# A change to a kernel

A Trainium2 kernel in raw Bass. Each change is traced through the code before it is run; then its result is given, and at the end why.

## The inputs

From the reference program:

~~~python
D_MODEL = 1024
BATCH = 1
SEQ = 1024
DEPTH = 1
DEC_BATCH = 8
DEC_SEQ = 4
PAST_LEN = 4096
PAGE_SIZE = 128
HEAD_DIM = 64
N_HEADS_A = 8
N_KV_A = 4
GQA_GROUP = N_HEADS_A // N_KV_A
N_HEADS_B = 8
DILATED_BRANCHES = ((128, 1), (512, 4), (2048, 16))
MAX_WINDOW = 2048
Q_BLOCK = 128
D_FF = 2816
CONV_W = 3
PLE_DIM = 256
RMS_EPS = 1e-6
NEG_INF = -1e30
ATTN_SCALE = HEAD_DIM ** -0.5
WIDTH_A_Q = N_HEADS_A * HEAD_DIM
WIDTH_A_KV = N_KV_A * HEAD_DIM
WIDTH_B = N_HEADS_B * HEAD_DIM
D_MIX = WIDTH_A_Q + WIDTH_B
D_IN = WIDTH_A_Q + 2 * WIDTH_A_KV + N_HEADS_A + 3 * WIDTH_B
SPLIT_POINTS = (WIDTH_A_Q,
                WIDTH_A_Q + WIDTH_A_KV,
                WIDTH_A_Q + 2 * WIDTH_A_KV,
                WIDTH_A_Q + 2 * WIDTH_A_KV + N_HEADS_A,
                WIDTH_A_Q + 2 * WIDTH_A_KV + N_HEADS_A + WIDTH_B,
                WIDTH_A_Q + 2 * WIDTH_A_KV + N_HEADS_A + 2 * WIDTH_B)
kernel_name = 'hymba_fox_dilated_convffn_step'
def setup_inputs(seed: int = 0) -> dict:
    key = jax.random.key(seed)
    ks = iter(jax.random.split(key, 40))
    nrm = lambda shape, scale: scale * jax.random.normal(next(ks), shape, jnp.float32)
    gain = lambda: 1.0 + nrm((DEPTH, D_MODEL), 0.1)
    n_pages = PAST_LEN // PAGE_SIZE
    n_pool = (DEC_BATCH * n_pages * 5) // 4
    win_len = min(MAX_WINDOW, PAST_LEN)
    perm = jax.random.permutation(next(ks), n_pool)
    page_table = perm[:DEC_BATCH * n_pages].reshape(DEC_BATCH, n_pages).astype(jnp.int32)
    return {
        'x_prompt': nrm((BATCH, SEQ, D_MODEL), 1.0),
        'x_sample': nrm((DEC_BATCH, DEC_SEQ, D_MODEL), 1.0),
        'p_prompt': nrm((DEPTH, BATCH, SEQ, PLE_DIM), 1.0),
        'p_sample': nrm((DEPTH, DEC_BATCH, DEC_SEQ, PLE_DIM), 1.0),
        'cache_fox_k': nrm((DEPTH, n_pool, PAGE_SIZE, N_KV_A, HEAD_DIM), 1.0),
        'cache_fox_v': nrm((DEPTH, n_pool, PAGE_SIZE, N_KV_A, HEAD_DIM), 1.0),
        'cache_fox_logf': jax.nn.log_sigmoid(2.5 + nrm((DEPTH, n_pool, PAGE_SIZE, N_HEADS_A), 1.0)),
        'cache_win_k': nrm((DEPTH, DEC_BATCH, win_len, N_HEADS_B, HEAD_DIM), 1.0),
        'cache_win_v': nrm((DEPTH, DEC_BATCH, win_len, N_HEADS_B, HEAD_DIM), 1.0),
        'state_conv': nrm((DEPTH, DEC_BATCH, CONV_W - 1, 2 * D_FF), 1.0),
        'page_table': page_table,
        'g_attn_pre': gain(),
        'w_in': nrm((DEPTH, D_MODEL, D_IN), D_MODEL ** -0.5),
        'b_forget': jax.random.uniform(next(ks), (DEPTH, N_HEADS_A), jnp.float32, 1.0, 4.0),
        'w_out': nrm((DEPTH, D_MIX, D_MODEL), D_MIX ** -0.5),
        'g_attn_post': gain(),
        'g_ffn_pre': gain(),
        'w_up': nrm((DEPTH, D_MODEL, 2 * D_FF), D_MODEL ** -0.5),
        'conv_w': nrm((DEPTH, CONV_W, 2 * D_FF), CONV_W ** -0.5),
        'conv_b': nrm((DEPTH, 2 * D_FF), 0.01),
        'w_down': nrm((DEPTH, D_FF, D_MODEL), D_FF ** -0.5),
        'g_ffn_post': gain(),
        'g_ple': gain(),
        'w_ple_gate': nrm((DEPTH, D_MODEL, D_MODEL), D_MODEL ** -0.5),
        'w_ple': nrm((DEPTH, PLE_DIM, D_MODEL), PLE_DIM ** -0.5),
    }
def setup_inputs(seed=0):
    import zlib
    import numpy as np
    out = dict(_drawn_inputs(seed))
    spreads = {}
    factors = {'conv_b': 7.087, 'g_ple': 4.817}
    for name, (base, spread) in spreads.items():
        noise = np.random.default_rng([zlib.crc32(name.encode()), seed]).standard_normal(out[name].shape)
        drawn = base * np.exp(spread * noise) if base else spread * noise
        out[name] = __import__('jax').numpy.asarray(drawn.astype(out[name].dtype))
    for name, factor in factors.items():
        out[name] = (out[name] * factor).astype(out[name].dtype)
    return out
~~~

## The kernel

This version passes the check below. Parts that the changes do not touch are left out, as marked.

~~~python
import numpy as np
import concourse.bass as bass
from concourse import mybir
from contextlib import ExitStack
F32 = mybir.dt.float32
F32R = mybir.dt.float32r
BF16 = mybir.dt.bfloat16
I32 = mybir.dt.int32
ALU = mybir.AluOpType
ACT = mybir.ActivationFunctionType
AX = mybir.AxisListType
ds = bass.ds
D_MODEL = 1024
SEQ = 1024
DEC_BATCH = 8
DEC_SEQ = 4
PAST_LEN = 4096
PAGE = 128
HEAD = 64
HEADS_A = 8
KV_A = 4
GROUP_A = HEADS_A // KV_A
HEADS_B = 8
# ... lines 24 to 27 left out
SCALE = HEAD ** -0.5
NEG = -1e30
N_PAGES = PAST_LEN // PAGE
P = 128
N_NEW = DEC_BATCH * DEC_SEQ
TOK = SEQ + N_NEW
KT = D_MODEL // P
TILES = [(t * P, P) for t in range(SEQ // P)] + [(SEQ, N_NEW)]
NT = len(TILES)
NPT = SEQ // P
CH = 512
LOGF_COL = 2 * CH
CHUNK_COLS = [0, CH, LOGF_COL + HEADS_A, LOGF_COL + HEADS_A + CH, LOGF_COL + HEADS_A + 2 * CH]
NC = len(CHUNK_COLS)
# ... lines 42 to 47 stand in the diff
    with ExitStack() as ctx:
        sb = lambda n, s, t=F32: ctx.enter_context(nc.sbuf_tensor(n, s, t))
        pb = lambda n, s, t=F32: ctx.enter_context(nc.psum_tensor(n, s, t))
        sem = lambda n: nc.alloc_semaphore(n)
        x_in = sb("p_x_in", [P, 2, D_MODEL])
        gain = sb("p_gain", [P, D_MODEL])
# ... lines 54 to 85 left out
        normed = sem("p_normed")
# ... lines 87 to 103 left out
        def evacuated(eng, c, t):
            if t % 2 == 0:
                eng.wait_ge(z_act, len(act_tiles) * c + t // 2 + 1)
            else:
                eng.wait_ge(z_dve, len(dve_tiles) * c + t // 2 + 1)
# ... lines 109 to 127 left out
        with nc.Block() as block:
            @block.sync
            def _(sp):
                def load_x(t):
                    t0, n = TILES[t]
                    if t >= 2:
                        sp.wait_ge(normed, t - 1)
# ... lines 135 to 150 left out
                for c in range(NC):
                    for t in range(NT):
# ... lines 153 to 155 left out
                        for c0, cols, rows in destinations(c, t):
                            sp.dma_start(rows, z_out[:TILES[t][1], t % 3, c0:c0 + cols]).then_inc(stored[t % 3], 16)
# ... lines 158 to 174 left out
            def _(act):
# ... lines 176 to 186 left out
                def square_tile(t):
                    n = TILES[t][1]
                    act.wait_ge(x_loaded[t % 2], 16 * (t // 2 + 1))
                    nc.scalar.activation(square[:n, :], x_in[:n, t % 2, :], ACT.Square,
                                         accum_out=mean_sq[:n, t:t + 1]).then_inc(squared, 1)
# ... lines 192 to 223 left out
            def _(dve):
# ... lines 225 to 279 left out
                bias = b_f[:, None, :].broadcast_to([P, NT, HEADS_A])
# ... lines 281 to 290 left out
            def _(pe):
                def transpose_tile(t):
                    n = TILES[t][1]
                    pe.wait_ge(normed, t + 1)
# ... lines 295 to 323 left out
def build_tables(nc, d, sh):
    with ExitStack() as ctx:
        sb = lambda n, s, t=F32: ctx.enter_context(nc.sbuf_tensor(n, s, t))
        sem = lambda n: nc.alloc_semaphore(n)
# ... lines 328 to 341 left out
        with nc.Block() as block:
            @block.gpsimd
            def _(pool):
                nc.gpsimd.iota(dist_i[:, :], pattern=[[-1, SEQ]], base=SEQ - P, channel_multiplier=1).then_inc(pool_step, 1)
                nc.gpsimd.memset(sh["ones"][:, :], 1.0).then_inc(pool_step, 1)
                nc.gpsimd.memset(sh["ident_bf"][:, :], 0.0).then_inc(pool_step, 1)
                nc.gpsimd.memset(sh["mask_bf"][:, :], 0.0).then_inc(pool_step, 1)
# ... lines 349 to 356 left out
            def _(pe):
# ... lines 358 to 360 left out
                nc.tensor.matmul(p_totals[:, :, :], sh["ones"][:, :], lf, start=True, stop=True).then_inc(sums_ready, 1)
            @block.vector
            def _(dve):
                steps = [0]
                def chained(ins):
                    steps[0] += 1
                    ins.then_inc(dve_step, 1)
                    dve.wait_ge(dve_step, steps[0])
                dve.wait_ge(pool_step, 1)
                chained(nc.vector.tensor_copy(sh["dist"][:, :], dist_i[:, :]))
                chained(nc.vector.tensor_scalar(count[:, :], sh["dist"][:, :], 128.0, None, ALU.is_le))
                for n, reach in ((3, 512.0), (15, 2048.0)):
                    chained(nc.vector.tensor_scalar(bits_i[:, :], dist_i[:, :], n, None, ALU.bitwise_and))
                    chained(nc.vector.tensor_scalar(near[:, :], bits_i[:, :], 0.0, None, ALU.is_equal))
                    chained(nc.vector.scalar_tensor_tensor(out=term[:, :], in0=sh["dist"][:, :], scalar=reach,
                                                           in1=near[:, :], op0=ALU.is_le, op1=ALU.mult))
                    chained(nc.vector.tensor_tensor(count[:, :], count[:, :], term[:, :], ALU.add))
                chained(nc.vector.scalar_tensor_tensor(out=count[:, :], in0=sh["dist"][:, :], scalar=0.0,
                                                       in1=count[:, :], op0=ALU.is_ge, op1=ALU.mult))
                chained(nc.vector.tensor_scalar(near[:, :], count[:, :], 1.0, None, ALU.max))
                dve.wait_ge(act_step, 1)
                chained(nc.vector.tensor_scalar(term[:, :], count[:, :], 0.0, NEG, ALU.is_equal, ALU.mult))
                chained(nc.vector.tensor_tensor(sh["log_count"][:, :], near[:, :], term[:, :], ALU.add))
                for h in range(HEADS_B):
                    last = nc.vector.memset(sh["neg_slope"][:, h:h + 1], -2.0 ** (-8.0 * (h + 1) / HEADS_B))
# ... lines 386 to 391 left out
                chained(nc.vector.tensor_tensor_scan(flat(sums), flat(carry), flat(totals), 0.0, ALU.mult, ALU.add))
                chained(nc.vector.tensor_tensor(totals[:, :, :], totals[:, :, :], sums[:, :, :], ALU.subtract))
                chained(nc.vector.tensor_tensor(sh["neg_c"][:, :, :], totals[:, :, :], p_within[:, :, :], ALU.subtract))
            @block.scalar
            def _(act):
                act.wait_ge(dve_step, 12)
                nc.scalar.activation(near[:, :], near[:, :], ACT.Ln).then_inc(act_step, 1)
def prompt_attention(nc, d, sh, kind):
    NK = 1 if kind == "A" else 2
# ... lines 401 to 406 stand in the diff
        n_ = kind.lower() + "_"
        sb = lambda n, s, t=F32: ctx.enter_context(nc.sbuf_tensor(n_ + n, s, t))
        pb = lambda n, s, t=F32: ctx.enter_context(nc.psum_tensor(n_ + n, s, t))
# ... lines 410 to 424 stand in the diff
        denom = sb("denom", [P, 4])
        recip = sb("recip", [P, 4])
# ... lines 427 to 475 stand in the diff
                kv = ("fk_p", "fv_p") if kind == "A" else ("wk_p", "wv_p")
                for i in range(PAIRS):
                    if i >= 1:
                        sp.wait_ge(high_ready, 2 * i)
                        sp.wait_ge(low_ready, 2 * i)
                    sp.dma_start(q_raw[:, :, :, :].rearrange("p t h e -> p t (h e)"),
                                 d["q_scratch"][0:SEQ, col0 + i * P:col0 + (i + 1) * P]
                                 .rearrange("(t p) e -> p t e", p=P)).then_inc(q_loaded, 16)
# ... lines 484 to 668 stand in the diff
    SEQS = DEC_BATCH // GROUPS
    RUNS = GROUPS * HEADS_A * SEQS
    with ExitStack() as ctx:
        sb = lambda n, s, t=F32: ctx.enter_context(nc.sbuf_tensor("c_" + n, s, t))
        pb = lambda n, s, t=F32: ctx.enter_context(nc.psum_tensor("c_" + n, s, t))
        sem = lambda n: nc.alloc_semaphore("c_" + n)
# ... lines 675 to 688 left out
        dist = sb("dist", [P, WIN_ROWS, HEADS_B, DEC_SEQ])
# ... lines 690 to 700 left out
        with nc.Block() as block:
# ... lines 702 to 775 left out
            def _(dve):
                steps = [0]
                def chained(ins):
                    steps[0] += 1
                    ins.then_inc(dve_step, 1)
# ... lines 781 to 841 left out
def sample_attention(nc, d, sh, kind):
    A = kind == "A"
    ROWS = N_PAGES // 2 if A else WIN_ROWS
    KEYSETS = N_PAGES if A else WIN_ROWS
    PAIRS = KV_A // 2 if A else HEADS_B // 2
    G = GROUP_A if A else 1
    QC = 2 * G * DEC_SEQ
    QN = PAIRS * QC
    KW = PAIRS * P
    HALVES = KW // HALF
    col0 = 0 if A else CH
    TURNS = DEC_BATCH // 2
    with ExitStack() as ctx:
        n_ = "d" + kind.lower() + "_"
        sb = lambda n, s, t=F32: ctx.enter_context(nc.sbuf_tensor(n_ + n, s, t))
        pb = lambda n, s, t=F32: ctx.enter_context(nc.psum_tensor(n_ + n, s, t))
        sem = lambda n: nc.alloc_semaphore(n_ + n)
        K_RING = ROWS if A else 2 * ROWS
        k_in = sb("k_in", [P, K_RING, CH])
        v_in = sb("v_in", [P, 2, KEYSETS, HALVES, HALF + 1])
        k_t = sb("k_t", [P, 2, CH])
# ... lines 863 to 869 left out
        probs = sb("probs", [P, 2, KEYSETS + 1, QN])
        part_max = sb("part_max", [P, 2, QN])
        all_max = sb("all_max", [P, 2, QN])
        recip = sb("recip", [QN, 2, HALVES])
        out_all = sb("out_all", [QN, DEC_BATCH, HALVES, HALF])
        p_scores = pb("p_scores", [P, 2, KEYSETS * QN if A else CH])
        p_turn = pb("p_turn", [P, 2, CH])
# ... lines 877 to 879 left out
        BATCH = ROWS // 4 if A else ROWS
        k_loaded = [sem(f"k_loaded{s}") for s in range(K_RING // BATCH)]
        v_loaded = [sem(f"v_loaded{s}") for s in range(2)]
        set_pe, set_dve = sem("set_pe"), sem("set_dve")
        turned = sem("turned")
        turn_act, turn_dve = sem("turn_act"), sem("turn_dve")
        scored = sem("scored")
        biased = sem("biased")
# ... lines 888 to 890 left out
        exped = sem("exped")
        ones_ready = sem("ones_ready")
        weighed = sem("weighed")
        recip_ready = sem("recip_ready")
        out_ready = sem("out_ready")
        spare = sem("spare")
# ... lines 897 to 901 left out
        def load_pages(eng, i, b, cache):
            keys = cache == "cache_fox_k"
            for r0 in range(0, ROWS, BATCH):
# ... lines 905 to 914 left out
                for e in range(2 * BATCH):
                    row, half = n + e // 2, e % 2
                    dst = k_in[:, row % K_RING, half * KW:(half + 1) * KW] if keys else v_in[:, b, row % ROWS * 2 + half, 0, 0:HALF]
                    done = k_loaded[n % K_RING // BATCH] if keys else v_loaded[b]
                    src = d[cache][0].rearrange("n s h e -> n s (h e)")[ds(ids[e], 1)].rearrange("o s e -> (o s) e")
                    eng.dma_start(dst, src).then_inc(done, 16)
        def load_window(eng, i, b, cache):
# ... lines 922 to 927 left out
            src = d[cache][0].rearrange("b s h e -> b s (h e)")[ds(2 * i + b, 1)].rearrange("o s e -> (o s) e")
# ... lines 929 to 944 left out
        with nc.Block() as block:
            @block.sync
            def _(sp):
# ... lines 948 to 963 left out
                for h in range(QN // DEC_SEQ):
                    f, c0 = divmod(h // G * HEAD, HALF)
# ... lines 966 to 987 left out
            def _(pe):
# ... lines 989 to 1001 left out
                with pe.Fori(0, TURNS) as i:
                    def turn(n):
                        b, r = divmod(n, ROWS)
                        if r % BATCH == 0:
                            uses = 2 * ROWS // K_RING
                            pe.wait_ge(k_loaded[n % K_RING // BATCH], K_LOADS * (uses * i + n // K_RING + 1))
                        pe.wait_ge(turn_act if n % 2 == 0 else turn_dve, ROWS * i + n // 2 + 1)
                        for j in range(4):
                            last = nc.tensor.transpose(p_turn[:, n % 2, j * P:(j + 1) * P],
                                                       k_in[:, n % K_RING, j * P:(j + 1) * P], sh["ident"][:, :])
                        last.then_inc(turned, 1)
                    def score(n):
                        b, r = divmod(n, ROWS)
                        pe.wait_ge(turn_act if n % 2 == 0 else turn_dve, ROWS * i + n // 2 + 2)
                        for j in range(4):
                            pair, keys = block_of(r, j)
                            c0 = keys * QN + pair * QC
                            nc.tensor.matmul(p_scores[:, b, c0:c0 + QC], k_t[:, n % 2, j * P:(j + 1) * P],
                                             q_blocks[:, ds(2 * i + b, 1), pair, :], start=True, stop=True)
# ... lines 1021 to 1046 left out
            def _(act):
                act.sem_inc(turn_act, 1)
                with act.Fori(0, TURNS) as i:
                    def evacuate(n):
                        act.wait_ge(turned, K_RING + 2 * ROWS * i + n + 1)
                        nc.scalar.copy(k_t[:, n % 2, :], p_turn[:, n % 2, :]).then_inc(turn_act, 1)
                    def exp(b):
                        act.wait_ge(shifted, 2 * i + b + 1)
                        act.wait_ge(weighed, 2 * i + b + 1)
                        nc.scalar.activation(probs[:, b], logits[:, b], ACT.Exp).then_inc(exped, 1)
# ... lines 1057 to 1063 left out
            def _(dve):
# ... lines 1065 to 1071 left out
                copies = 0
                for kv in range(2 * PAIRS):
                    pair, kh = divmod(kv, 2)
                    for g in range(G):
                        tile, row = (kv, g * HEAD) if A else (pair, kh * HEAD)
                        src = p_turn[row:row + HEAD, 0, tile * N_NEW:(tile + 1) * N_NEW]\
# ... lines 1078 to 1086 left out
                    def evacuate(n):
                        dve.wait_ge(turned, K_RING + 2 * ROWS * i + n + 1)
                        nc.vector.tensor_copy(k_t[:, n % 2, :], p_turn[:, n % 2, :]).then_inc(turn_dve, 1)
# ... lines 1090 to 1114 left out
                    def normalise(b):
                        dve.wait_ge(weighed, 2 + 2 * i + b + 1)
                        for f, p_out in enumerate(p_outs):
                            last = nc.vector.reciprocal(recip[:, b, f:f + 1], p_out[:QN, b, 64 + HALF:64 + HALF + 1])
                        last.then_inc(recip_ready, 1)
                        dve.wait_ge(recip_ready, 2 * i + b + 1)
                        for f, p_out in enumerate(p_outs):
                            last = nc.vector.tensor_scalar(
                                out_all[:, ds(2 * i + b, 1), f, :].rearrange("p o e -> p (o e)"),
                                p_out[:QN, b, 64:64 + HALF], recip[:, b, f:f + 1], None, ALU.mult)
                        last.then_inc(out_ready, 1)
# ... lines 1126 to 1148 left out
        sb = lambda n, s, t=F32: ctx.enter_context(nc.sbuf_tensor("o_" + n, s, t))
        pb = lambda n, s, t=F32: ctx.enter_context(nc.psum_tensor("o_" + n, s, t))
        sem = lambda n: nc.alloc_semaphore("o_" + n)
# ... lines 1152 to 1162 left out
        p_turn = pb("p_turn", [P, 2, D_MODEL])
# ... lines 1164 to 1169 left out
        turned, turn_read = sem("turned"), sem("turn_read")
# ... lines 1171 to 1245 left out
                        nc.tensor.transpose(p_sum[:, 0:4 * KT], gains_in[:, :], sh["ident"][:4 * KT, :4 * KT])
# ... lines 1247 to 1256 left out
                    nc.tensor.matmul(p_sum[:, 0:PIECE], sh["ones"][:, :], sum_sq[:, q, :],
                                     start=True, stop=True).then_inc(sum_done, 1)
# ... lines 1259 to 1310 left out
                    nc.vector.tensor_tensor(mix_lo[:, k, :], sh["rows_t"][:, k, :], mix_hi[:, k, :].bitcast(F32),
                                            ALU.subtract).then_inc(mix_lo_ready, 1)
# ... lines 1313 to 1336 left out
        sb = lambda n, s, t=F32: ctx.enter_context(nc.sbuf_tensor("f_" + n, s, t))
        pb = lambda n, s, t=F32: ctx.enter_context(nc.psum_tensor("f_" + n, s, t))
        sem = lambda n: nc.alloc_semaphore("f_" + n)
# ... lines 1340 to 1352 left out
        before = sb("before", [P, UT, 2 + STATE])
# ... lines 1354 to 1357 left out
        p_turn = pb("p_turn", [P, CH])
# ... lines 1359 to 1378 left out
        turned, turn_read, cleared = sem("turned"), sem("turn_read"), sem("cleared")
        spare = sem("spare")
# ... lines 1381 to 1496 left out
                    nc.tensor.matmul(p_sum[:, 0:PIECE], sh["ones"][:, :], sum_sq[:, :], start=True, stop=True)\
# ... lines 1498 to 1647 left out
                def normalise(p):
                    def low(k):
                        dve.wait_ge(xn_hi_ready, KT * p + k + 1)
                        nc.vector.tensor_tensor(xn_lo[:, k, :], xn[:, k % 2, :], xn_hi[:, k, :].bitcast(F32),
                                                ALU.subtract).then_inc(xn_lo_ready, 1)
                    for k in range(KT):
                        if k >= 2:
                            dve.wait_ge(xn_lo_ready, KT * p + k - 1)
                        nc.vector.scalar_tensor_tensor(out=xn[:, k % 2, :], in0=x_t[:, k, p * PIECE:(p + 1) * PIECE],
                                                       scalar=gains[:, 1, k:k + 1], in1=rstd[:, :],
                                                       op0=ALU.mult, op1=ALU.mult).then_inc(xn_ready, 1)
                        if k >= 1:
                            low(k - 1)
                    low(KT - 1)
# ... lines 1662 to 1733 left out
        sb = lambda n, s, t=F32: ctx.enter_context(nc.sbuf_tensor("g_" + n, s, t))
        pb = lambda n, s, t=F32: ctx.enter_context(nc.psum_tensor("g_" + n, s, t))
        sem = lambda n: nc.alloc_semaphore("g_" + n)
# ... lines 1737 to 1760 left out
        turned, out_act, out_dve = sem("turned"), sem("out_act"), sem("out_dve")
# ... lines 1762 to 1817 left out
                    nc.tensor.matmul(p_sum[:, 0:PIECE], sh["ones"][:, :], sum_sq[:, q, :], start=True, stop=True)\
# ... lines 1819 to 1942 left out
        sh = tensors(ctx, {"ident": ([P, P],), "ones": ([P, P],), "logf": ([P, NT, HEADS_A],)})
        first = nc.snapshot_sems()
        norm_and_project(nc, d, sh)
        sh |= tensors(ctx, {"rows_t": ([P, KT, TOK],), "gains": ([P, 4, KT],), "taps": ([P, 4, UT],), "eps": ([P, 1],)})
# ... lines 1947 to 1951 left out
                sh |= tensors(prompt, {"dist": ([P, SEQ],), "log_count": ([P, SEQ],), "neg_c": ([P, HEADS_A, NPT],)})
# ... lines 1953 to 2018 left out
~~~

## The check

Each version is built for the chip and then run in the instruction-level simulator with its race detector on. The run must end, and the outputs must be finite and agree with the reference within bounds. A version can fail by a data race, a semaphore race, a deadlock, NaN or inf, wrong values, a read of memory that it has not written, or a refusal by the build. The simulator fills memory that was never written with NaN and refuses most reads of bytes that still belong to an earlier tile. The race detector takes semaphore waits and drains, with what follows from them, as order. Queue order serves between TensorE's matmuls and transposes, except in the row-tile case below; on another engine it does not order a compute instruction's write after an earlier compute instruction's read, whatever the distance. It also counts as data races, when nothing orders them, two engines on one PSUM bank and 32-partition quadrant, reads included; two matmuls from different row tiles of one tiling mode into one bank and quadrant; and two Pool instructions in which different Q7 cores both read or both write the same 16 partitions, the cores being counted from each operand's start partition. A wait on an engine's compute instruction covers its earlier compute instructions. Most reads of SBUF or PSUM bytes last written under another tensor's name are refused, padding included.

## Change 1, to the kernel above

~~~diff
--- before.py
+++ after.py
@@ -42,6 +42,7 @@
 DENSE_ROWS = 4
 WIN_ROWS = DENSE_ROWS + (WINDOW - DENSE_ROWS * P) // (P * 16 // DEC_SEQ)
 HALF = 2 * P
+QB_ORDER = [4, 0, 5, 1, 6, 2, 7, 3]
 RMAX = bass.bass_isa.ReduceOp.max
 RADD = bass.bass_isa.ReduceOp.add
 def norm_and_project(nc, d, sh):
@@ -401,6 +402,9 @@
     KW = NK * HEAD
     PAIRS = 4
     UNITS = 2 * NPT
+    ALL = PAIRS * UNITS
+    ORDER = QB_ORDER
+    COPIES = 2 // NK
     TILE0 = 0 if kind == "A" else CH // P
     col0 = 0 if kind == "A" else CH
     with ExitStack() as ctx:
@@ -410,15 +414,15 @@
         sem = lambda n: nc.alloc_semaphore(n_ + n)
         q_raw = sb("q_raw", [P, NPT, 2, HEAD])
         k_raw = sb("k_raw", [P, NPT, NK, HEAD])
-        v_raw = sb("v_raw", [P, NPT, 2 * HEAD])
+        v_raw = sb("v_raw", [P, 2, NPT, 2 * HEAD])
         q_parts = sb("q_parts", [P, NPT, 2, 2, HEAD])
         k_high = sb("k_high", [P, NPT, NK, 2, HEAD])
         k_low = sb("k_low", [P, NPT, NK, 2, HEAD])
-        diag = sb("diag", [P, 2, NPT, P])
-        q_t = sb("q_t", [P, 2, SEQ], F32R)
-        kh_t = sb("kh_t", [P, NK, SEQ], F32R)
-        kl_t = sb("kl_t", [P, NK, SEQ], F32R)
-        bias = sb("bias", [P, 2, SEQ])
+        diag = sb("diag", [P, 2, NPT, P]) if kind == "A" else None
+        q_t = sb("q_t", [P, 2, 2, SEQ], F32R)
+        kh_t = sb("kh_t", [P, 2, NK, SEQ], F32R)
+        kl_t = sb("kl_t", [P, 2, NK, SEQ], F32R)
+        bias = sb("bias", [P, 2, 2, SEQ])
         probs = sb("probs", [P, 4, SEQ])
         probs_t = sb("probs_t", [P, 2, NPT, 2, P])
         neg_max = sb("neg_max", [P, 4])
@@ -427,49 +431,62 @@
         p_scores = pb("p_scores", [P, 2, SEQ])
         p_turn = pb("p_turn", [P, 2, CH])
         p_out = pb("p_out", [P, 2, CH])
-        q_loaded, k_loaded = sem("q_loaded"), sem("k_loaded")
-        v_loaded = sem("v_loaded")
-        high_ready, low_ready, diag_ready = sem("high_ready"), sem("low_ready"), sem("diag_ready")
+        q_loaded, k_loaded, v_loaded = sem("q_loaded"), sem("k_loaded"), sem("v_loaded")
+        high_ready, low_ready = sem("high_ready"), sem("low_ready")
+        diag_ready = sem("diag_ready")
         turned = sem("turned")
         turn_act, turn_dve = sem("turn_act"), sem("turn_dve")
-        scored = sem("scored")
-        biased = sem("biased")
-        exped = sem("exped")
+        scored, biased, exped = sem("scored"), sem("biased"), sem("exped")
         summed = sem("summed")
         normed = sem("normed")
         weighed = sem("weighed")
         out_read = sem("out_read")
-        bias_ready = sem("bias_ready")
-        spare = sem("spare")
         stack_events = [("q", h, half) for h in range(2) for half in range(2)]
         stack_events += [(part, h, half) for part in ("kh", "kl") for h in range(NK) for half in range(2)]
         if kind == "A":
             stack_events += [("bias", h, half) for h in range(2) for half in range(2)]
-        units = [(h, qb) for qb in range(NPT) for h in range(2)]
-        groups = []
-        for u, (h, qb) in enumerate(units):
+        NS = len(stack_events)
+        def unit(u):
+            i, v = divmod(u, UNITS)
+            return i, v % 2, ORDER[v // 2], u // 2
+        events, step_events, stack_end = [], [], {}
+        FIRST_STACK = 3
+        for s in stack_events:
+            events.append((0,) + s)
+        stack_end[0] = len(events) - 1
+        for u in range(ALL):
+            i, h, qb, _ = unit(u)
+            mine = []
             for b0 in range(0, qb + 1, 4):
-                groups.append((u, b0, min(4, qb + 1 - b0)))
-        NS, NG = len(stack_events), len(groups)
-        NE = NS + NG
-        assert NS % 2 == 0 and NE % 2 == 0
-        groups_of = lambda u: [g for g, x in enumerate(groups) if x[0] == u]
-        def wait_turned(eng, i, e):
-            eng.wait_ge(turned, NE * i + e + 1)
-        def stack_evacuate(eng, i, e, copy):
-            what, h, half = stack_events[e]
-            to = {"q": q_t, "kh": kh_t, "kl": kl_t, "bias": bias}[what]
-            wait_turned(eng, i, e)
-            copy(to[:, h, half * CH:(half + 1) * CH], p_turn[:, e % 2, :])\
-                .then_inc(turn_act if e % 2 == 0 else turn_dve, 1)
-        def probs_evacuate(eng, i, g, copy):
-            e = NS + g
-            u, b0, nb = groups[g]
-            h, qb = units[u]
-            wait_turned(eng, i, e)
-            eng.wait_ge(weighed, NPT * i + qb + 1)
-            copy(probs_t[:, qb % 2, b0:b0 + nb, h, :], p_turn[:, e % 2, 0:nb * P].rearrange("p (b q) -> p b q", q=P))\
-                .then_inc(turn_act if e % 2 == 0 else turn_dve, 1)
+                mine.append(len(events))
+                events.append((u, b0, min(4, qb + 1 - b0)))
+            s = u % UNITS - FIRST_STACK
+            if i + 1 < PAIRS and 0 <= s < NS:
+                mine.append(len(events))
+                events.append((i + 1,) + stack_events[s])
+                stack_end[i + 1] = len(events) - 1
+            step_events.append(mine)
+        assert FIRST_STACK + NS < UNITS
+        groups_of = lambda u: [e for e in step_events[u] if len(events[e]) == 3]
+        def wait_read(eng, e):
+            eng.wait_ge(turn_act if e % 2 == 0 else turn_dve, e // 2 + 1)
+        def wait_stacks(eng, i):
+            wait_read(eng, stack_end[i])
+            wait_read(eng, stack_end[i] - 1)
+        def evacuate(eng, e, copy):
+            eng.wait_ge(turned, e + 1)
+            if len(events[e]) == 3:
+                u, b0, nb = events[e]
+                _, h, _, block = unit(u)
+                if block >= 2:
+                    eng.wait_ge(weighed, block - 1)
+                ins = copy(probs_t[:, block % 2, b0:b0 + nb, h, :],
+                           p_turn[:, e % 2, 0:nb * P].rearrange("p (b q) -> p b q", q=P))
+            else:
+                i, what, h, half = events[e]
+                to = {"q": q_t, "kh": kh_t, "kl": kl_t, "bias": bias}[what]
+                ins = copy(to[:, i % 2, h, half * CH:(half + 1) * CH], p_turn[:, e % 2, :])
+            ins.then_inc(turn_act if e % 2 == 0 else turn_dve, 1)
         with nc.Block() as block:
             @block.sync
             def _(sp):
@@ -484,185 +501,210 @@
                     sp.dma_start(k_raw[:, :, :, :].rearrange("p t h e -> p t (h e)"),
                                  d[kv[0]][:, i * KW:(i + 1) * KW].rearrange("(t p) e -> p t e", p=P))\
                         .then_inc(k_loaded, 16)
-                    copies = 2 // NK
                     if i >= 1:
-                        sp.wait_ge(v_loaded, 16 * copies * i)
-                        sp.wait_ge(weighed, 2 + NPT * i)
-                    for c in range(copies):
-                        sp.dma_start(v_raw[:, :, c * KW:(c + 1) * KW],
+                        sp.wait_ge(v_loaded, 16 * COPIES * i)
+                    if i >= 2:
+                        sp.wait_ge(weighed, NPT * (i - 1))
+                    for c in range(COPIES):
+                        sp.dma_start(v_raw[:, i % 2, :, c * KW:(c + 1) * KW],
                                      d[kv[1]][:, i * KW:(i + 1) * KW].rearrange("(t p) e -> p t e", p=P))\
                             .then_inc(v_loaded, 16)
             @block.scalar
             def _(act):
-                act.sem_inc(turn_act, 1)
-                act.sem_inc(out_read, 2)
-                with act.Fori(0, PAIRS) as i:
-                    act.wait_ge(q_loaded, 16 * i + 16)
-                    act.wait_ge(scored, UNITS * i + 1)
+                def split_q(i):
+                    act.wait_ge(q_loaded, 16 * (i + 1))
+                    if i >= 1:
+                        act.wait_ge(turned, stack_end[i - 1] + 1)
                     nc.scalar.activation(q_parts[:, :, :, 0, :].bitcast(F32R), q_raw[:, :, :, :], ACT.Copy, scale=SCALE)\
                         .then_inc(high_ready, 1)
-                    act.wait_ge(k_loaded, 16 * i + 16)
+                def split_k(i):
+                    act.wait_ge(k_loaded, 16 * (i + 1))
                     for t in range(2):
                         ins = nc.scalar.activation(k_high[:, :, :, t, :].bitcast(F32R), k_raw[:, :, :, :], ACT.Copy)
                     ins.then_inc(high_ready, 1)
-                    for e in range(0, NS, 2):
-                        stack_evacuate(act, i, e, nc.scalar.copy)
-                    def exp_unit(u):
-                        n = (units[u][1] + 1) * P
-                        act.wait_ge(biased, 2 + UNITS * i + u + 1)
-                        nc.scalar.activation(probs[:, u % 4, 0:n], probs[:, u % 4, 0:n], ACT.Exp,
-                                             bias=neg_max[:, u % 4:u % 4 + 1], scale=-1.0,
-                                             accum_out=denom[:, u % 4:u % 4 + 1]).then_inc(exped, 1)
-                    def read_out(qb):
-                        act.wait_ge(weighed, 2 + NPT * i + qb + 1)
-                        for h in range(2):
-                            part = slice(h * HEAD, (h + 1) * HEAD)
-                            ins = nc.scalar.activation(
-                                sh["rows_t"][part, ds(TILE0 + i, 1), qb * P:(qb + 1) * P].rearrange("p o q -> p (o q)"),
-                                p_out[part, qb % 2, h * P:(h + 1) * P], ACT.Copy)
-                        ins.then_inc(out_read, 1)
-                    for u in range(UNITS):
-                        exp_unit(u)
-                        if u >= 2:
-                            for g in groups_of(u - 2):
-                                if (NS + g) % 2 == 0:
-                                    probs_evacuate(act, i, g, nc.scalar.copy)
-                        if u >= 4 and u % 2 == 1:
-                            read_out((u - 5) // 2)
-                    for u in (UNITS, UNITS + 1):
-                        for g in groups_of(u - 2):
-                            if (NS + g) % 2 == 0:
-                                probs_evacuate(act, i, g, nc.scalar.copy)
-                    read_out(NPT - 2)
-                    read_out(NPT - 1)
+                def exp(u):
+                    n = (unit(u)[2] + 1) * P
+                    act.wait_ge(biased, u + 1)
+                    nc.scalar.activation(probs[:, u % 4, 0:n], probs[:, u % 4, 0:n], ACT.Exp,
+                                         bias=neg_max[:, u % 4:u % 4 + 1], scale=-1.0,
+                                         accum_out=denom[:, u % 4:u % 4 + 1]).then_inc(exped, 1)
+                def read_out(n):
+                    i, _, qb, _ = unit(2 * n)
+                    act.wait_ge(weighed, n + 1)
+                    for h in range(2):
+                        part = slice(h * HEAD, (h + 1) * HEAD)
+                        ins = nc.scalar.activation(sh["rows_t"][part, TILE0 + i, qb * P:(qb + 1) * P],
+                                                   p_out[part, n % 2, h * P:(h + 1) * P], ACT.Copy)
+                    ins.then_inc(out_read, 1)
+                split_q(0)
+                split_k(0)
+                for e in range(0, NS, 2):
+                    evacuate(act, e, nc.scalar.copy)
+                for u in range(ALL + 2):
+                    if u < ALL:
+                        exp(u)
+                        i, v = divmod(u, UNITS)
+                        if v == 0 and i + 1 < PAIRS:
+                            split_q(i + 1)
+                        if v == 1 and i + 1 < PAIRS:
+                            split_k(i + 1)
+                    if u >= 2:
+                        for e in step_events[u - 2]:
+                            if e % 2 == 0:
+                                evacuate(act, e, nc.scalar.copy)
+                    if u >= 5 and u % 2 == 1:
+                        read_out((u - 5) // 2)
+                for n in range((ALL + 1 - 5) // 2 + 1, ALL // 2):
+                    read_out(n)
             @block.vector
             def _(dve):
-                dve.sem_inc(turn_dve, 1)
-                dve.sem_inc(biased, 2)
-                with dve.Fori(0, PAIRS) as i:
+                def split_q(i):
                     dve.wait_ge(high_ready, 2 * i + 1)
                     nc.vector.scalar_tensor_tensor(out=q_parts[:, :, :, 1, :].bitcast(F32R), in0=q_raw[:, :, :, :],
                                                    scalar=SCALE, in1=q_parts[:, :, :, 0, :], op0=ALU.mult,
                                                    op1=ALU.subtract).then_inc(low_ready, 1)
+                def split_k(i):
                     dve.wait_ge(high_ready, 2 * i + 2)
                     for t in range(2):
                         ins = nc.vector.tensor_tensor(k_low[:, :, :, t, :].bitcast(F32R), k_raw[:, :, :, :],
                                                       k_high[:, :, :, t, :], ALU.subtract)
                     ins.then_inc(low_ready, 1)
-                    for h in range(2):
-                        if kind == "A":
-                            ins = nc.vector.tensor_tensor(
-                                diag[:, h], sh["ident"][:, None, :].broadcast_to([P, NPT, P]),
-                                sh["neg_c"][:, ds(2 * i + h, 1), :].rearrange("p o t -> p (o t)")[:, :, None]
-                                .broadcast_to([P, NPT, P]), ALU.mult)
-                        else:
-                            ins = nc.vector.scalar_tensor_tensor(
-                                out=bias[:, h, :], in0=sh["dist"][:, :], scalar=sh["neg_slope"][:, ds(2 * i + h, 1)],
-                                in1=sh["log_count"][:, :], op0=ALU.mult, op1=ALU.add)
+                def make_bias(i, h):
+                    if kind == "A":
+                        ins = nc.vector.tensor_tensor(
+                            diag[:, h], sh["ident"][:, None, :].broadcast_to([P, NPT, P]),
+                            sh["neg_c"][:, 2 * i + h, :][:, :, None].broadcast_to([P, NPT, P]), ALU.mult)
+                    else:
+                        ins = nc.vector.scalar_tensor_tensor(
+                            out=bias[:, i % 2, h, :], in0=sh["dist"][:, :],
+                            scalar=sh["neg_slope"][:, 2 * i + h:2 * i + h + 1],
+                            in1=sh["log_count"][:, :], op0=ALU.mult, op1=ALU.add)
                     ins.then_inc(diag_ready, 1)
-                    for e in range(1, NS, 2):
-                        stack_evacuate(dve, i, e, nc.vector.tensor_copy)
-                    def bias_unit(u):
-                        h, qb = units[u]
-                        n = (qb + 1) * P
-                        b0 = 0 if kind == "A" else SEQ - n
-                        if u >= 4:
-                            dve.wait_ge(turned, NE * i + NS + groups_of(u - 4)[-1] + 1)
-                        dve.wait_ge(scored, UNITS * i + u + 2)
-                        dve.sem_inc(spare, 1)
-                        nc.vector.tensor_tensor_reduce(out=probs[:, u % 4, 0:n], in0=p_scores[:, u % 2, 0:n],
-                                                       in1=bias[:, h, b0:b0 + n], scale=-1.0, scalar=3e38,
-                                                       op0=ALU.add, op1=ALU.min,
-                                                       accum_out=neg_max[:, u % 4:u % 4 + 1]).then_inc(biased, 1)
-                    dve.wait_ge(turn_act, 1 + NE // 2 * i + NS // 2)
-                    dve.wait_ge(turn_dve, 1 + NE // 2 * i + NS // 2)
-                    dve.wait_ge(diag_ready, i + 1)
-                    dve.sem_inc(spare, 1)
-                    for u in range(UNITS + 2):
-                        if u < UNITS:
-                            bias_unit(u)
-                        if 1 <= u <= UNITS:
-                            dve.wait_ge(exped, UNITS * i + u)
-                            nc.vector.reciprocal(recip[:, (u - 1) % 4:(u - 1) % 4 + 1],
-                                                 denom[:, (u - 1) % 4:(u - 1) % 4 + 1]).then_inc(summed, 1)
-                            n = (units[u - 1][1] + 1) * P
-                            dve.wait_ge(summed, UNITS * i + u)
-                            nc.vector.tensor_scalar(probs[:, (u - 1) % 4, 0:n], probs[:, (u - 1) % 4, 0:n],
-                                                    recip[:, (u - 1) % 4:(u - 1) % 4 + 1], None, ALU.mult)\
-                                .then_inc(normed, 1)
-                        if u >= 2:
-                            for g in groups_of(u - 2):
-                                if (NS + g) % 2 == 1:
-                                    probs_evacuate(dve, i, g, nc.vector.tensor_copy)
+                def bias_unit(u):
+                    i, h, qb, _ = unit(u)
+                    n = (qb + 1) * P
+                    b0 = 0 if kind == "A" else SEQ - n
+                    if u % UNITS == 0:
+                        wait_stacks(dve, i)
+                        dve.wait_ge(diag_ready, 2 * (i + 1))
+                    if u >= 4:
+                        dve.wait_ge(turned, groups_of(u - 4)[-1] + 1)
+                    dve.wait_ge(scored, u + 1)
+                    nc.vector.tensor_tensor_reduce(out=probs[:, u % 4, 0:n], in0=p_scores[:, u % 2, 0:n],
+                                                   in1=bias[:, i % 2, h, b0:b0 + n], scale=-1.0, scalar=3e38,
+                                                   op0=ALU.add, op1=ALU.min,
+                                                   accum_out=neg_max[:, u % 4:u % 4 + 1]).then_inc(biased, 1)
+                def normalise(u):
+                    n = (unit(u)[2] + 1) * P
+                    dve.wait_ge(exped, u + 1)
+                    nc.vector.reciprocal(recip[:, u % 4:u % 4 + 1], denom[:, u % 4:u % 4 + 1]).then_inc(summed, 1)
+                    dve.wait_ge(summed, u + 1)
+                    nc.vector.tensor_scalar(probs[:, u % 4, 0:n], probs[:, u % 4, 0:n], recip[:, u % 4:u % 4 + 1],
+                                            None, ALU.mult).then_inc(normed, 1)
+                split_q(0)
+                split_k(0)
+                make_bias(0, 0)
+                make_bias(0, 1)
+                for e in range(1, NS, 2):
+                    evacuate(dve, e, nc.vector.tensor_copy)
+                for u in range(ALL + 2):
+                    i, v = divmod(u, UNITS)
+                    if u < ALL:
+                        bias_unit(u)
+                    if 1 <= u <= ALL:
+                        normalise(u - 1)
+                    if i + 1 < PAIRS:
+                        if v == 1:
+                            split_q(i + 1)
+                        if v == 2:
+                            split_k(i + 1)
+                        if v in (4, 6):
+                            if v == 4 and kind == "A":
+                                dve.wait_ge(turned, stack_end[i] + 1)
+                            make_bias(i + 1, (v - 4) // 2)
+                    if u >= 2:
+                        for e in step_events[u - 2]:
+                            if e % 2 == 1:
+                                evacuate(dve, e, nc.vector.tensor_copy)
             @block.tensor
             def _(pe):
-                pe.sem_inc(scored, 1)
-                pe.sem_inc(weighed, 2)
-                def wait_bank(i, e):
-                    pe.wait_ge(turn_act if e % 2 == 0 else turn_dve, NE // 2 * i + e // 2 + 1)
-                with pe.Fori(0, PAIRS) as i:
-                    for e, (what, h, half) in enumerate(stack_events):
-                        wait_bank(i, e)
-                        if what == "bias":
-                            pe.wait_ge(diag_ready, i + 1)
-                            nc.tensor.matmul(p_turn[:, e % 2, :], sh["ones"][:, :],
-                                             diag[:, h, half * 4:(half + 1) * 4, :].rearrange("p t m -> p (t m)"),
-                                             start=True, stop=True).then_inc(turned, 1)
-                            continue
-                        pe.wait_ge(low_ready, 2 * i + (1 if what == "q" else 2))
-                        src = {"q": q_parts, "kh": k_high, "kl": k_low}[what]
-                        for j in range(4):
+                def stack(e):
+                    i, what, h, half = events[e]
+                    if e >= 2:
+                        wait_read(pe, e - 2)
+                    if what == "bias":
+                        pe.wait_ge(diag_ready, 2 * i + h + 1)
+                        nc.tensor.matmul(p_turn[:, e % 2, :], sh["ones"][:, :],
+                                         diag[:, h, half * 4:(half + 1) * 4, :].rearrange("p t m -> p (t m)"),
+                                         start=True, stop=True).then_inc(turned, 1)
+                        return
+                    pe.wait_ge(low_ready, 2 * i + (1 if what == "q" else 2))
+                    src = {"q": q_parts, "kh": k_high, "kl": k_low}[what]
+                    for j in range(4):
+                        last = nc.tensor.transpose(p_turn[:, e % 2, j * P:(j + 1) * P],
+                                                   src[:, half * 4 + j, h].rearrange("p s e -> p (s e)"),
+                                                   sh["ident"][:, :])
+                    last.then_inc(turned, 1)
+                def score(u):
+                    i, h, qb, _ = unit(u)
+                    n = (qb + 1) * P
+                    if u % UNITS == 0:
+                        wait_stacks(pe, i)
+                    if u >= 2:
+                        pe.wait_ge(biased, u - 1)
+                    for c0 in range(0, n, CH):
+                        c1 = min(n, c0 + CH)
+                        masked = kind == "A" and c1 == n
+                        for part, k_t in enumerate((kh_t, kl_t)):
+                            last = nc.tensor.matmul(p_scores[:, u % 2, c0:c1], q_t[:, i % 2, h, qb * P:(qb + 1) * P],
+                                                    k_t[:, i % 2, h % NK, c0:c1], start=(part == 0),
+                                                    stop=(part == 1 and not masked))
+                        if masked:
+                            last = nc.tensor.matmul(p_scores[:, u % 2, n - P:n], sh["ident_bf"][:, :],
+                                                    sh["mask_bf"][:, :], start=False, stop=True)
+                    last.then_inc(scored, 1)
+                def turn(u):
+                    pe.wait_ge(normed, u + 1)
+                    for e in groups_of(u):
+                        _, b0, nb = events[e]
+                        if e >= 2:
+                            wait_read(pe, e - 2)
+                        for j in range(nb):
                             last = nc.tensor.transpose(p_turn[:, e % 2, j * P:(j + 1) * P],
-                                                       src[:, half * 4 + j, h].rearrange("p s e -> p (s e)"),
+                                                       probs[:, u % 4, (b0 + j) * P:(b0 + j + 1) * P],
                                                        sh["ident"][:, :])
                         last.then_inc(turned, 1)
-                    pe.wait_ge(turn_act, 1 + NE // 2 * i + NS // 2)
-                    pe.wait_ge(turn_dve, 1 + NE // 2 * i + NS // 2)
-                    pe.wait_ge(v_loaded, 16 * (2 // NK) * (i + 1))
-                    def score(u):
-                        h, qb = units[u]
-                        n = (qb + 1) * P
-                        pe.wait_ge(biased, UNITS * i + u + 1)
-                        for c0 in range(0, n, CH):
-                            c1 = min(n, c0 + CH)
-                            masked = kind == "A" and c1 == n
-                            for part, k_t in enumerate((kh_t, kl_t)):
-                                last = nc.tensor.matmul(p_scores[:, u % 2, c0:c1], q_t[:, h, qb * P:(qb + 1) * P],
-                                                        k_t[:, h % NK, c0:c1], start=(part == 0),
-                                                        stop=(part == 1 and not masked))
-                            if masked:
-                                last = nc.tensor.matmul(p_scores[:, u % 2, n - P:n], sh["ident_bf"][:, :],
-                                                        sh["mask_bf"][:, :], start=False, stop=True)
-                        last.then_inc(scored, 1)
-                    def turn(u):
-                        pe.wait_ge(normed, UNITS * i + u + 1)
-                        for g in groups_of(u):
-                            _, b0, nb = groups[g]
-                            wait_bank(i, NS + g)
-                            for j in range(nb):
-                                last = nc.tensor.transpose(p_turn[:, (NS + g) % 2, j * P:(j + 1) * P],
-                                                           probs[:, u % 4, (b0 + j) * P:(b0 + j + 1) * P],
-                                                           sh["ident"][:, :])
-                            last.then_inc(turned, 1)
-                    def weigh(qb):
-                        pe.wait_ge(out_read, NPT * i + qb + 1)
-                        for g in groups_of(2 * qb) + groups_of(2 * qb + 1):
-                            e = NS + g
-                            pe.wait_ge(turn_act if e % 2 == 0 else turn_dve, NE // 2 * i + e // 2 + 2)
-                        for b in range(qb + 1):
-                            last = nc.tensor.matmul(p_out[:, qb % 2, 0:2 * P],
-                                                    v_raw[:, b, :], probs_t[:, qb % 2, b, :, :],
-                                                    start=(b == 0), stop=(b == qb))
-                        last.then_inc(weighed, 1)
-                    score(0)
-                    score(1)
-                    for u in range(UNITS):
-                        if u + 2 < UNITS:
-                            score(u + 2)
-                        turn(u)
-                        if u >= 2 and u % 2 == 0:
-                            weigh(u // 2 - 1)
-                    weigh(NPT - 1)
+                def weigh(n, half):
+                    i, _, qb, _ = unit(2 * n)
+                    blocks = range(qb + 1)
+                    if half == 0:
+                        if n % NPT == 0:
+                            pe.wait_ge(v_loaded, 16 * COPIES * (i + 1))
+                        if n >= 2:
+                            pe.wait_ge(out_read, n - 1)
+                        for e in groups_of(2 * n) + groups_of(2 * n + 1):
+                            wait_read(pe, e)
+                    for b in blocks[:qb // 2 + 1] if half == 0 else blocks[qb // 2 + 1:]:
+                        last = nc.tensor.matmul(p_out[:, n % 2, 0:2 * P], v_raw[:, i % 2, b, :],
+                                                probs_t[:, n % 2, b, :, :], start=(b == 0), stop=(b == qb))
+                        if b == qb:
+                            last.then_inc(weighed, 1)
+                for e in range(NS):
+                    stack(e)
+                score(0)
+                score(1)
+                for u in range(ALL):
+                    if u + 2 < ALL:
+                        score(u + 2)
+                    if u >= 3:
+                        weigh((u - 3) // 2, (u - 3) % 2)
+                    turn(u)
+                    for e in step_events[u]:
+                        if len(events[e]) == 4:
+                            stack(e)
+                weigh(ALL // 2 - 2, 1)
+                weigh(ALL // 2 - 1, 0)
+                weigh(ALL // 2 - 1, 1)
 def sample_tables(nc, d, sh):
     POOL_ROWS = d["cache_fox_logf"].shape[1]
     GROUPS = DEC_BATCH * N_PAGES // P
~~~

### Trace

1. Hunks in order.
 - `QB_ORDER` is added: eight query blocks, large and small alternating.
 - Constants `ALL`, `ORDER` and `COPIES` are added.
 - `v_raw`, `q_t`, `kh_t`, `kl_t` and `bias` get a leading dimension of 2. `diag` exists for kind A only.
 - Semaphores `bias_ready` and `spare` go. The per-pair `groups` list becomes one global `events` list with `step_events` and `stack_end`. `wait_read`, `wait_stacks` and `evacuate` are new.
 - The sync hunk lets `v_raw` run one pair ahead, slot `i % 2`.
 - The scalar, vector and tensor hunks replace `Fori` by flat loops over 64 units. Stacks for pair i+1 are interleaved into pair i. The priming increments are gone.

2. Space. For kind B the printed tensors come to q_raw 4, k_raw 4, v_raw 8, q_parts 8, k_high 8, k_low 8, q_t 16, kh_t 16, kl_t 16, bias 16, probs 16, probs_t 16 = 136 KiB. Kind A gives 118 KiB. Net growth is 28 KiB in each. `rows_t` takes another 33 KiB, `dist` and `log_count` 8 KiB. About 177 KiB plus small tensors stands against the roughly 208 KiB usable that the Trainium skill states under SBUF size. Some shared tensors are left out, so the total is not complete. PSUM is unchanged: 8 + 4 + 4 KiB.

3. Event numbering, kind A. `stack_events` has 4 q, 2 kh, 2 kl and 4 bias, so NS = 12. Kind B: 4 + 4 + 4 = 12. Events 0 to 11 are pair 0's stacks, `stack_end[0]` = 11. A unit with qb at least 4 has two groups, otherwise one. With the new order, pair 0 gives:
 - v0: 12, 13; v1: 14, 15; v2: 16.
 - v3: 17, stack 18; v4: 19, 20, stack 21; v5: 22, 23, stack 24.
 - v6: 25, stack 26; v7: 27, stack 28; v8: 29, 30, stack 31; v9: 32, 33, stack 34.
 - v10: 35, stack 36; v11: 37, stack 38; v12: 39, 40, stack 41; v13: 42, 43, stack 44.
 - v14: 45, stack 46; v15: 47.
 So `stack_end[1]` = 46, placed in step 14, since `s = u % UNITS - FIRST_STACK` equals 11 at u = 14.

4. Are bank reads counted correctly without priming? `wait_read(eng, e)` asks for `e // 2 + 1` on the semaphore of e's parity. ACT evacuates even events in list order, DVE odd ones. Events 0 and 1 need no earlier read, guarded by `if e >= 2`. Event 12 waits turn_act >= 6, given by event 10. This closes, and each `p_turn` bank has one reader engine.

5. First trips of the scores. PE runs stacks 0 to 11, then `score(0)` with `wait_stacks(pe, 0)`: turn_dve >= 6 (event 11) and turn_act >= 6 (event 10). Both evacuations stand in the prologues of DVE and ACT, so this passes. `score(2)` at u = 0 waits biased >= 1, given by `bias_unit(0)`.

6. Can `q_parts` be overwritten too soon? `split_q(1)` stands on ACT at u = 0 and waits `turned` >= 12, all pair 0 stacks. PE waited on low_ready before those, so DVE's read of the high part is covered too. `split_k(1)` follows on ACT after that same wait. DVE's writes wait on high_ready 3 and 4. The `q_raw` reload for pair 1 waits high_ready and low_ready >= 2. For A, `make_bias(1, 0)` waits `turned` >= 12 before rewriting `diag`. Closed by these waits.

7. The probability buffers. `bias_unit(u)` reuses slot `u % 4` after `turned` covers the last group of u - 4, which implies exp and normalise of u - 4. The evacuation to `probs_t` waits weighed >= block - 1, so block n - 2 has been consumed. `weigh(n, 0)` waits both units' groups and, from n = 2, out_read >= n - 1. For qb = 0 the second half is empty, and the increment sits on b == qb in the first half. No early race is found.

8. Middle trip, u = 3. PE issues `score(5)`, `weigh(0, 0)`, `turn(3)` (event 17), then stack 18. Stack 18 needs low_ready >= 3, from DVE's `split_q(1)` at v = 1. ACT evacuates 18 at its u = 5, before `read_out(0)`. Progress continues: DVE at u = 6 evacuates block 2's first group (event 19) after weighed >= 1, set by `weigh(0, 1)` at PE's u = 4.

9. Pair boundary on PE: is event 46 issued before something waits on it? At u = 14 the loop body runs in the order `score(u + 2)`, `weigh`, `turn(u)`, then `for e in step_events[u]` with `stack(e)`. Here `score(16)` has `u % UNITS == 0` and calls `wait_stacks(pe, 1)`. That asks turn_act >= 46 // 2 + 1 = 24 and turn_dve >= 45 // 2 + 1 = 23. Up to then PE has issued events through 44 only. Event 45 comes from `turn(14)` and event 46 from `stack(46)`, both after this wait on the same queue.

10. Could the counts be met in another way? Only `evacuate` increments turn_act and turn_dve. Even events 0 to 44 give turn_act = 23; odd events 1 to 43 give turn_dve = 22. ACT's evacuation of 46 starts with `eng.wait_ge(turned, e + 1)`, that is turned >= 47, while PE stands at 45. PE waits on ACT, ACT waits on PE: a closed cycle, in both kinds since the numbering is the same.

11. The assertion `FIRST_STACK + NS < UNITS` reads 15 < 16 and passes, so it does not stop this. It keeps the last stack within the pair, but `score` runs two units ahead, which it does not allow for.

12. DVE has the same fault independently. At u = 16, `bias_unit(16)` calls `wait_stacks(dve, 1)` and needs turn_dve >= 23, the evacuation of event 45. That event is in `step_events[14]`, which DVE evacuates at the end of its own iteration 16, after `bias_unit(16)`.

13. Remaining places, briefly. `v_raw` pair 2 waits weighed >= 8, the end of pair 0, before reusing slot 0. `sh["rows_t"]` with an integer `TILE0 + i` is a plain static index. Each semaphore here is raised by one engine or by waited DMAs, so no semaphore race is seen.

14. Weighing. The steps traced up to unit 14 show no race or refusal. The cycle in steps 9 and 10 is certain on every schedule, because PE waits in program order for the evacuation of a transpose that it issues later. The forecast is a deadlock at the first pair boundary, with `score(16)` stuck on turn_act >= 24.

Verdict before the run: it deadlocks (chance of passing: 2 in 100).

### Result

The version deadlocked.

~~~text
DeadlockException: Deadlock detected!
simulate(): machine quiescent with 9 timeline(s) still parked — deadlock:
  Core 0: PE waits for ACT, ACT waits for PE.
  The program has branches, so an instruction said to be still to come may never run.
  Core 0: PE is stuck at I-3556 (EventSemaphore, just before kernel.py:659): a_turn_act (Sem141) is 23 and must be >= 24. ACT I-2216 (TensorCopy, kernel.py:488) would add 1, but comes 5 instructions after I-2208, where ACT is stuck; 48 more instructions would add to it.
  Core 0: ACT is stuck at I-2208 (Activation, kernel.py:536): a_weighed (Sem148) is 5 and must be >= 6. PE I-3562 (Matmult, kernel.py:688) would add 1, but comes 6 instructions after I-3556, where PE is stuck; 26 more instructions would add to it.
  Core 0: SP is stuck at I-2085 (DMACopy, kernel.py:509): a_weighed (Sem148) is 5 and must be >= 8. PE I-3562 (Matmult, kernel.py:688) would add 1, but comes 6 instructions after I-3556, where PE is stuck; 26 more instructions would add to it.
  Core 0: PL is stuck at I-4512 (EventSemaphore): barrier_Pool_Activation_PE_DVE_SP_gather (Sem96) is 0 and must be >= 4. SP I-4509 (Drain, just before kernel.py:498) would add 1, but comes 9 instructions after I-2085, where SP is stuck; 35 more instructions would add to it.
  Core 0: DVE is stuck at I-2705 (EventSemaphore, just before kernel.py:593): a_turn_act (Sem141) is 23 and must be >= 24. ACT I-2216 (TensorCopy, kernel.py:488) would add 1, but comes
~~~

## Trying a fix

Steps 9 to 11 found this. `score(16)` holds PE at a_turn_act 23, needing 24, before `stack(46)`. ACT's a_weighed 5, needing 6, is `read_out(5)`, behind the same PE wait. The last stack must sit in step 13; the assertion must demand that. The DVE part is cut.

~~~diff
--- before.py
+++ after.py
@@ -451,5 +451,5 @@
             return i, v % 2, ORDER[v // 2], u // 2
         events, step_events, stack_end = [], [], {}
-        FIRST_STACK = 3
+        FIRST_STACK = 2
         for s in stack_events:
             events.append((0,) + s)
@@ -467,5 +467,5 @@
                 stack_end[i + 1] = len(events) - 1
             step_events.append(mine)
-        assert FIRST_STACK + NS < UNITS
+        assert FIRST_STACK + NS <= UNITS - 2
         groups_of = lambda u: [e for e in step_events[u] if len(events[e]) == 3]
         def wait_read(eng, e):
~~~

`stack_end[1]` becomes 45, in step 13, issued before `score(16)`. ACT and DVE evacuate step 13 in iteration 15, ACT before `read_out(5)` and DVE before `bias_unit(16)`, so both waits become reachable. The first stack, now in step 2, still finds low_ready 3 from `split_q(1)` at v = 1; bias stacks start at step 10, after `make_bias`. Space is unchanged. A race in later pairs, hidden so far, is the remaining risk; none shows on a recount. Chance of passing: 87 in 100.

The patched version passed the check.

The pass confirms that the boundary waits are reachable and shows no race in later pairs or in kind B; the patched version was not run on a chip. The patch cures the fault and keeps the interleaving, giving up only one step of delay before the stacks start. "must sit in step 13" is too strict: step 13 is the latest that serves. No run tested the tighter assertion alone.

## Why change 1 failed

The deciding rule: a queue cannot pass a wait that can be met, directly or through another engine, only after a later instruction of that same queue. Before the change, each pair issued all its stacks ahead of `score(0)`, and `if u + 2 < UNITS` kept the lookahead within the pair. A chip would hang as well (not run); the Trainium skill, under debugging hangs, lists unsatisfiable semaphore waits as a cause.

The trace in hindsight. Step 9 decided it, with the numbering of step 3, which recounts correctly. Step 14 calls the blocked item "a transpose that it issues later"; in kind A, the kind that hung, event 46 is the last bias stack, a matmul with `ones`. Step 10 closes the cycle through ACT's wait turned >= 47, a real wait, but ACT parks before it, in `read_out(5)`. Step 12's turn_dve >= 23 is likewise real, yet DVE stops first on turn_act, since `wait_stacks` asks for `stack_end[1]` before its predecessor. The failing run stopped in kind A; kind B has the same numbering. The space doubt of step 2 is settled by the patched version's pass.

To carry over. When a software-pipelined loop calls the next stage ahead, as `score(u + 2)` does, check that everything its boundary wait counts is issued ahead of that call in program order, not merely before the boundary unit, and that the engines that evacuate it can do so without anything queued behind the wait. The evacuation may come in a later-numbered iteration of its own engine, as it does for ACT here.
